# A change to a kernel

A Trainium2 kernel in raw Bass. Each change is traced through the code before it is run; then its result is given, and at the end why.

## The inputs

From the reference program:

~~~python
D_MODEL = 1024
BATCH = 1
SEQ = 1024
DEPTH = 1
GRID_W = 64
CTX_LEN = 256
MLA_HEADS = 8
QK_NOPE = 64
QK_ROPE = 32
V_HEAD = 64
Q_LORA = 384
KV_LORA = 256
Q_BLOCK = 128
ROPE_THETA = 10000.0
MLA_SCALE = (QK_NOPE + QK_ROPE) ** -0.5
M_HEADS = 4
M_DQK = 64
M_DV = 128
CHUNK = 128
N_EXPERTS = 32
TOP_K = 4
D_FF = 1024
SWIGLU_LIMIT = 7.0
SWIGLU_ALPHA = 1.702
MOE_BLOCK = 128
EPS = 1e-6
MLA_WIDTH = MLA_HEADS * V_HEAD
MLSTM_WIDTH = M_HEADS * M_DV
MIX_WIDTH = MLA_WIDTH + MLSTM_WIDTH
IN_SPLITS = (Q_LORA, KV_LORA, QK_ROPE, M_HEADS * M_DQK, M_HEADS * M_DQK, MLSTM_WIDTH, MLSTM_WIDTH, 4 * M_HEADS)
IN_WIDTH = sum(IN_SPLITS)
kernel_name = "hybrid_mla_mlstm_moe_dit_block"
_drawn_inputs = setup_inputs
def setup_inputs(seed: int = 0) -> dict:
    key = jax.random.key(seed)
    ks = jax.random.split(key, 24)
    L, D = DEPTH, D_MODEL
    nrm = lambda k, shape, scale: jax.random.normal(k, shape, jnp.float32) * scale
    gain = lambda k, shape: 1.0 + nrm(k, shape, 0.05)
    b_gates = (nrm(ks[9], (L, 4, M_HEADS), 0.3) + jnp.array([0.0, 3.0, 0.0, 3.0], jnp.float32)[None, :, None]).reshape(L, 4 * M_HEADS)
    return {
        "x": nrm(ks[0], (BATCH, SEQ, D), 1.0),
        "c": nrm(ks[1], (BATCH, D), 1.0),
        "ctx": nrm(ks[2], (BATCH, CTX_LEN, D), 1.0),
        "c_ctx": nrm(ks[3], (D,), 1.0),
        "w_mod": nrm(ks[4], (L, D, 6 * D), D ** -0.5),
        "b_mod": nrm(ks[5], (L, 6 * D), 0.01),
        "norm1_g": gain(ks[6], (L, D)),
        "w_in": nrm(ks[7], (L, D, IN_WIDTH), D ** -0.5),
        "b_gates": b_gates,
        "q_norm_g": gain(ks[8], (L, Q_LORA)),
        "w_uq": nrm(ks[10], (L, Q_LORA, MLA_HEADS * (QK_NOPE + QK_ROPE)), Q_LORA ** -0.5),
        "kv_norm_g": gain(ks[11], (L, KV_LORA)),
        "w_ukv": nrm(ks[12], (L, KV_LORA, MLA_HEADS * (QK_NOPE + V_HEAD)), KV_LORA ** -0.5),
        "m_norm_g": gain(ks[13], (L, MLSTM_WIDTH)),
        "w_out": nrm(ks[14], (L, MIX_WIDTH, D), MIX_WIDTH ** -0.5),
        "norm2_g": gain(ks[15], (L, D)),
        "router_w": nrm(ks[16], (L, D, N_EXPERTS), D ** -0.5),
        "router_b": nrm(ks[17], (L, N_EXPERTS), 0.01),
        "w_gu": nrm(ks[18], (L, N_EXPERTS, D, 2 * D_FF), D ** -0.5),
        "b_gu": nrm(ks[19], (L, N_EXPERTS, 2 * D_FF), 0.01),
        "w_down": nrm(ks[20], (L, N_EXPERTS, D_FF, D), D_FF ** -0.5),
        "b_down": nrm(ks[21], (L, N_EXPERTS, D), 0.01),
        "final_norm_g": gain(ks[22], (D,)),
    }
def setup_inputs(seed=0):
    import zlib
    import numpy as np
    out = dict(_drawn_inputs(seed))
    spreads = {}
    factors = {'q_norm_g': 6.347, 'router_b': 3.201, 'b_gu': 8.0, 'b_down': 8.0}
    for name, (base, spread) in spreads.items():
        noise = np.random.default_rng([zlib.crc32(name.encode()), seed]).standard_normal(out[name].shape)
        drawn = base * np.exp(spread * noise) if base else spread * noise
        out[name] = __import__('jax').numpy.asarray(drawn.astype(out[name].dtype))
    for name, factor in factors.items():
        out[name] = (out[name] * factor).astype(out[name].dtype)
    return out
~~~

## The kernel

This version passes the check below. Parts that the changes do not touch are left out, as marked.

~~~python
from collections import namedtuple
from contextlib import contextmanager
import numpy as np
import concourse.bass as bass
from concourse import mybir
F32 = mybir.dt.float32
F32R = mybir.dt.float32r
BF16 = mybir.dt.bfloat16
I32 = mybir.dt.int32
U32 = mybir.dt.uint32
ALU = mybir.AluOpType
ACT = mybir.ActivationFunctionType
AX = mybir.AxisListType
P = 128
D = 1024
# ... lines 16 to 22 left out
EPS = 1e-6
QL, KVL, NOPE, ROPE, VH, HEADS = 384, 256, 64, 32, 64, 8
MH, MQK, MV = 4, 64, 128
NE, TOPK, FF = 32, 4, 1024
# ... lines 27 to 37 left out
M_G1, M_SH2, M_SC2, M_G2 = (D * i for i in range(2, 6))
RELEASED = []
@contextmanager
def semaphores(nc, phase):
    taken = []
    def sem(name):
        taken.append(nc.alloc_semaphore(f"{phase}_{name}"))
        return taken[-1]
# ... lines 46 to 48 left out
    def __init__(self, eng, sem, start=0):
        self.eng, self.sem, self.start, self.n = eng, sem, start, 0
# ... lines 51 to 59 left out
    def run(self, offset, items):
        out = []
        for name, shape, dt in items:
            out.append(self.at(name, shape, dt, offset))
            size = int(np.prod(shape[1:])) * (2 if dt == BF16 else 4)
            offset += -(-size // 32) * 32
        return out, offset
def phase_modulation(nc, a, m, PS):
    WIDE = 2 * D
    with semaphores(nc, "modulation") as sem:
# ... lines 70 to 74 left out
        s_v, s_vt, s_ld = sem("vec_rows_in"), sem("vec_rows_transposed"), sem("loads_done")
# ... lines 76 to 89 left out
        with nc.Block() as block:
# ... lines 91 to 112 left out
            def _(dve):
                chain = Chain(dve, s_cd)
                dve.memset(m.eps[:, :], EPS)
# ... lines 116 to 139 left out
            def _(pe):
# ... lines 141 to 143 left out
                pe.wait_ge(s_v, 6 * 16)
# ... lines 145 to 162 left out
            def _(act):
                act.preload_act_table_set("natural_log_exp_and_others")
                bsrc = a["b_mod"][:, 0:WIDE].rearrange("l (r p) -> (l r) p", p=P)
                for x in range(2):
                    act.dma_start(vrows[16 * x:16 * x + 16, :], bsrc).then_inc(s_v, 16)
                for name, r in (("norm1_g", R_N1), ("q_norm_g", R_QN), ("kv_norm_g", R_KVN), ("m_norm_g", R_MN)):
                    src = a[name].rearrange("l (r p) -> (l r) p", p=P)
                    act.dma_start(vrows[r:r + src.shape[0], :], src).then_inc(s_v, 16)
                act.dma_start(m.bgates[:, :], a["b_gates"].to_broadcast([P, 16])).then_inc(s_ld, 16)
# ... lines 172 to 174 left out
                act.activation(cexp[:, :], PS[:, 2, 0:16], ACT.Exp, scale=-1.0).then_inc(s_exp, 1)
# ... lines 176 to 178 left out
                act.activation(st[:, 3:4], st[:, 0:1], ACT.Ln, bias=m.eps[:, 0:1], scale=1.0 / D).then_inc(s_st, 1)
                act.wait_ge(s_st, 2)
                act.activation(st[:, 4:5], st[:, 3:4], ACT.Exp, scale=-0.5).then_inc(s_st, 1)
def phase_projection(nc, a, m, PS):
# ... lines 183 to 185 left out
    with semaphores(nc, "projection") as sem:
# ... lines 187 to 196 left out
        s_oh, s_ol, s_sh, s_sl = sem("ogate_weights_hi"), sem("ogate_weights_lo"), sem("sweep_hx_hi_ready"), sem("sweep_hx_lo_ready")
# ... lines 198 to 208 left out
        (wm,), end = m.run(o_lat, [("later_wmod", [P, KD, 512], F32)])
        assert end <= m.W
        (xn, bm), end = m.run(SB0 + 4608, [("xn", [P, D], F32), ("later_bmod", [P, TX, P], F32)])
# ... lines 212 to 226 left out
        (junk, st, mraw, mrow0, mrow1), end = m.run(after_hx + 8192, [
            ("junk", [P, D], BF16), ("stats", [P, 16], F32), ("later_raw", [P, P], F32),
            ("later_row0", [P, P], F32), ("later_row1", [P, P], F32)])
        assert end <= 229344
        mrow, xt = (mrow0, mrow1), (m.x0, m.x1)
        (cqn, ckvn, krn, krt, selp, kw0, kw1), end = m.run(after_hx, [
            ("cqn", [P, QL], F32), ("ckvn", [P, KVL], F32), ("krn", [P, ROPE], F32), ("krt", [P, ROPE], F32),
            ("selp", [ROWS, 4, P], F32), ("kw0", [P, MH, MQK], F32), ("kw1", [P, MH, MQK], F32)])
        assert end <= after_hx + 8192
        (gg, gab, gln, ra, rwi, rem, rm, rws, mprev, rdec, m.qcol, m.dcol), end = m.run(m.wA_at, [
            ("gates", [P, NT, P], F32), ("gab", [P, NT, 8], F32), ("gln", [P, NT, 8], F32),
            ("ra", [ROWS, KEYS], F32), ("rwi", [ROWS, KEYS], F32), ("rem", [ROWS, KEYS], F32),
            ("rm", [ROWS, KEYS], F32), ("rws", [ROWS, KEYS], F32), ("mprev", [ROWS, NT + 1], F32), ("rdec", [ROWS, NT], F32),
            ("qcol", [P, 4, NT, 8], F32), ("dcol", [P, 4, NT], F32)])
        assert end <= m.R1
        ri, rf, rb = ra, rwi, rem
        (m.mkT,), end = m.run(m.R1, [("mkT", [P, 2, SEQ], F32)])
# ... lines 244 to 250 left out
        (cst0, cst1), end = m.run(m.R1 + 5 * 4096, [("cst0", [P, 2, MV + 1], F32), ("cst1", [P, 2, MV + 1], F32)])
# ... lines 252 to 263 left out
        def spread(sp, x):
            i, d = TC + (x - 1) // 2, (x - 1) % 2
            t, b = ORDER[d][i], x % 4
            sp.dma_start(m.rowm[b].rearrange("p h n -> p (h n)"), a["rowm"][t:t + 1, d, :].to_broadcast([P, MH * P])).then_inc(m.s_bc[b], 16)
            for e in range(2):
                sp.dma_start(m.roww[b][64 * e:64 * e + 64, :, :].rearrange("p c n -> p (c n)"),
                             a["roww"][t:t + 1, d, e, :].to_broadcast([64, 2 * P])).then_inc(m.s_bc[b], 16)
        m.spread, m.ORDER = spread, ORDER
        with nc.Block() as block:
            @block.gpsimd
            def _(pool):
# ... lines 275 to 293 left out
                for n, t, d in CTX:
# ... lines 295 to 297 left out
                    pool.tensor_tensor(m.kw[d][:, :, :], m.mk[:, t, :].rearrange("p (h n) -> p h n", h=MH),
                                       w.to_broadcast([P, MH, MQK]), ALU.mult).then_inc(s_kw, 1)
            @block.sync
            def _(sp):
                def store(u, j):
                    sp.wait_ge(s_mr, u + 1)
                    sp.dma_start(a["mod"][0:1, u * 512 + M_G1:u * 512 + M_G1 + 512].rearrange("a (g n) -> (a g) n", g=4),
# ... lines 305 to 343 left out
            def _(act):
                chain = Chain(act, s_ca)
                def rstd(ssq, out, n, signal):
                    chain.done(act.activation(st[:, 3:4], ssq, ACT.Ln, bias=m.eps[:, 0:1], scale=1.0 / n))
                    act.activation(out, st[:, 3:4], ACT.Exp, scale=-0.5).then_inc(signal, 1)
# ... lines 349 to 354 left out
                def hx_copy(t):
                    act.wait_ge(s_xT, t + 1) if t else act.wait_ge(m.s_xT0, 1)
                    sc, sh = (m.s1c, R_CSH1) if t < TC else (m.s1x, R_SH1)
                    for k in range(KD // 2):
                        ins = act.activation(hx[t][:, k, :], T[:, k * P:(k + 1) * P], ACT.Identity,
                                             scale=sc[:, k:k + 1], bias=m.cols[:, sh + k:sh + k + 1])
# ... lines 361 to 387 left out
                for t in range(NT):
# ... lines 389 to 394 left out
                    else:
                        act.wait_ge(s_kv, NT)
                        act.wait_ge(s_wO, 16 * KD)
                        for c in range(4):
                            act.activation(wOh[:, 2 * c:2 * c + 2, :], m.wO[:, 2 * c:2 * c + 2, :], ACT.Copy).then_inc(s_oh, 1)
# ... lines 400 to 404 left out
                    if x:
                        act.wait_ge(s_mu, t - TC + 1)
                        act.activation(m.mqT[:, :, (t - TC) * P:(t - TC + 1) * P], PS[:, 5, 0:2 * P].rearrange("p (c n) -> p c n", c=2),
                                       ACT.Copy, scale=MQK ** -0.5).then_inc(s_emq, 1)
# ... lines 409 to 418 left out
                for t in range(NT):
# ... lines 420 to 430 left out
                    if t == 1:
                        act.wait_ge(s_fa, 1)
                        chain.done(act.activation(gln[:, :, :], gab[:, :, :], ACT.Exp, scale=-1.0))
                        act.activation(gln[:, :, :], gln[:, :, :], ACT.Ln, bias=1.0).then_inc(s_fl, 1)
                    if t == 6:
                        for n, (r, scale) in enumerate(((rwi, -1.0), (rem, -1.0), (rws, 1.0), (rdec, 1.0))):
                            act.wait_ge(s_ex, n + 1)
                            act.activation(r[:, :], r[:, :], ACT.Exp, scale=scale).then_inc(s_exd, 1)
                    if x:
                        act.wait_ge(s_cT, t + 1)
                        for k in range(QK_):
                            ins = act.activation(m.cqT[:, k, (t - TC) * P:(t - TC + 1) * P], T[:, k * P:(k + 1) * P], ACT.Copy,
                                                 scale=m.cols[:, R_QN + k:R_QN + k + 1])
                        act.activation(m.mkT[:, 0, (t - TC) * P:(t - TC + 1) * P], T[:, QL:QL + P], ACT.Copy).then_inc(s_cTa, 1)
            @block.vector
            def _(dve):
# ... lines 447 to 481 left out
                for t in range(NT):
# ... lines 483 to 492 left out
                    else:
                        for c in range(4):
                            dve.wait_ge(s_oh, c + 1)
# ... lines 496 to 522 left out
                def gate_parts():
                    dve.wait_ge(s_evg, NT)
                    dve.wait_ge(s_cst, 1)
                    bias = m.bgates[:, :].rearrange("p (a n) -> p a n", a=1).to_broadcast([P, NT, 16])
                    gd.done(dve.tensor_tensor(m.g16[:, :, :], m.g16[:, :, :], bias, ALU.add))
# ... lines 528 to 561 left out
                def exponents():
                    mp = mprev[:, 0:NT].rearrange("p (t o) -> p t o", o=1)
                    dve.tensor_tensor(c3(rwi), c3(rm), mp.to_broadcast([ROWS, NT, P]), ALU.subtract).then_inc(s_ex, 1)
                    dve.tensor_tensor(rem[:, :], rm[:, :], rb[:, :], ALU.add).then_inc(s_ex, 1)
                    for half, e in ((0, P - 1), (32, 0)):
                        ml = c3(rm)[half:half + 32, :, e:e + 1]
                        ins = dve.tensor_tensor(c3(rws)[half:half + 32], c3(ra)[half:half + 32], ml.to_broadcast([32, NT, P]), ALU.subtract)
# ... lines 569 to 768 left out
def phase_mlstm(nc, a, m, PS):
    STEPS = [(x, TC + (x - 1) // 2, (x - 1) % 2) for x in range(1, 2 * TX + 1)]
    QA, QWI, QEM, QWS = range(4)
    UB = (4, 7)
    with semaphores(nc, "mlstm") as sem:
# ... lines 774 to 777 left out
        (m.hsum,), end = m.run(m.W, [("hsum", [P, TX, MH * MV], F32)])
        (ptt0, ptt1, ewt0, ewt1, qw0, qw1, other, small), end = m.run(end, [
            ("ptt0", [P, MH, P], F32), ("ptt1", [P, MH, P], F32), ("ewt0", [P, MH, P], F32), ("ewt1", [P, MH, P], F32),
            ("qw0", [P, 2, P], F32), ("qw1", [P, 2, P], F32), ("other", [P, MH * MV], F32), ("small", [P, 3, MH], F32)])
# ... lines 782 to 804 left out
        with nc.Block() as block:
# ... lines 806 to 816 left out
            def _(pool):
                for x, i, d in STEPS:
# ... lines 819 to 828 left out
                    pool.tensor_tensor(kw[d][:, :, :], m.mk[:, t, :].rearrange("p (h n) -> p h n", h=MH),
                                       w.to_broadcast([P, MH, MQK]), ALU.mult).then_inc(s_kw, 1)
            @block.scalar
            def _(act):
                for x, i, d in STEPS:
# ... lines 834 to 837 left out
                    for h in range(MH):
                        ins = act.activation(ewt[d][:, h, :], m.rowm[b][:, h, :], ACT.Exp, scale=-1.0,
                                             bias=m.qcol[:, QA, t, 4 * d + h:4 * d + h + 1])
# ... lines 841 to 844 left out
            def _(dve):
# ... lines 846 to 853 left out
                for x, i, d in STEPS:
# ... lines 855 to 863 left out
                    r = inv.unsqueeze(3).to_broadcast([P, 2, 2, MV])
# ... lines 865 to 914 left out
def phase_attention(nc, a, m, PS):
# ... lines 916 to 920 left out
    with semaphores(nc, "attention") as sem:
# ... lines 922 to 926 left out
        s_kh, s_kl, s_v = sem("k_hi_kept"), sem("k_lo_kept"), sem("v_kept")
# ... lines 928 to 935 left out
        items, end = m.run(base, [
            ("attnT", [P, HEADS // 2, SEQ], F32), ("qTh0", [DQ + 1, SEQ], F32R), ("qTh1", [DQ + 1, SEQ], F32R),
            ("qTl0", [DQ + 1, SEQ], F32R), ("qTl1", [DQ + 1, SEQ], F32R), ("kTl1", [DQ + 1, KEYS], F32R)])
        m.attnT, qTh0, qTh1, qTl0, qTl1, kTl1 = items
        assert end <= m.early_at
        items, end = m.run(m.early_end, [
            ("negmax", [P, NQ], F32), ("acc0", [P, HALF], F32),
            ("pairI", [P, VH], F32), ("qraw", [DQ, SEQ], F32), ("rtmp", [P, HALF], F32),
            ("msv", [P, 4, MH], F32), ("msln", [P, MH], F32)])
# ... lines 945 to 948 left out
        (kTh0, kTh1, kTl0), end = m.run(m.R1, [
            ("kTh0", [DQ + 1, KEYS], F32R), ("kTh1", [DQ + 1, KEYS], F32R), ("kTl0", [DQ + 1, KEYS], F32R)])
# ... lines 951 to 980 left out
        with nc.Block() as block:
            @block.sync
            def _(sp):
# ... lines 984 to 996 left out
                for dst, row in ((g1bc, M_G1), (s2bc, M_SC2), (sh2bc, M_SH2)):
                    sp.dma_start(dst[:, :], a["mod"][0:1, row:row + D].to_broadcast([P, D])).then_inc(s_oe, 16)
                sp.dma_start(n2bc[:, :], a["norm2_g"].to_broadcast([P, D])).then_inc(s_oe, 16)
                sp.dma_start(rbbc[:, :], a["router_b"].to_broadcast([P, NE])).then_inc(s_oe, 16)
# ... lines 1001 to 1034 left out
            def _(act):
# ... lines 1036 to 1048 left out
                def mixer_rstd(h):
# ... lines 1050 to 1053 left out
                    act.activation(msln[:, :], msv[:, 2, :], ACT.Ln, bias=m.eps[:, 0:1], scale=1.0 / MV).then_inc(s_gl, 1)
                    act.wait_ge(s_gl, h + 1)
                    act.activation(msv[:, 1, :], msln[:, :], ACT.Exp, scale=-0.5).then_inc(s_gr, 1)
                def sums_inverse(h, half):
                    act.wait_ge(s_ot, 2 * h + (half + 1))
                    act.activation(inv[0:VH, :], PS[VH:P, O0, :], ACT.Ln).then_inc(s_ls, 1)
                    act.wait_ge(s_ls, 2 * h + (half + 1))
                    act.activation(inv[0:VH, :], inv[0:VH, :], ACT.Exp, scale=-1.0).then_inc(s_rc, 1)
# ... lines 1062 to 1067 left out
                def v_copies(lo, hi):
                    for t in range(lo, hi):
                        act.wait_ge(s_vp, t + 1)
                        act.activation(vall[:, t, :, 0:VH], PS[:, T0 + t % 3, :].rearrange("p (h n) -> p h n", h=HEADS), ACT.Copy).then_inc(s_v, 1)
# ... lines 1072 to 1078 left out
                act.wait_ge(s_v, NT)
# ... lines 1080 to 1106 left out
            def _(dve):
# ... lines 1108 to 1149 left out
                def mixer_gate(h):
# ... lines 1151 to 1153 left out
                    dve.tensor_scalar(v, msv[:, 2, :], 1.0 / MV, EPS, ALU.mult, ALU.add).then_inc(s_gc, 1)
# ... lines 1155 to 1160 left out
                    c.done(dve.tensor_tensor(x3, x3, r.rearrange("p (h o) -> p h o", o=1).to_broadcast([P, MH, MV]), ALU.mult))
# ... lines 1162 to 1211 left out
            def _(pe):
# ... lines 1213 to 1229 left out
                def project_v(t):
                    if t >= 3:
                        pe.wait_ge(s_v, t - 2)
# ... lines 1233 to 1297 left out
                pe.wait_ge(s_v, NT)
# ... lines 1299 to 1326 left out
def phase_output(nc, a, m, PS):
    with semaphores(nc, "output") as sem:
        s_pad, s_bi, s_bp = sem("padding_rows_stored"), sem("expert_biases_in"), sem("expert_bias_parts")
        s_x = [sem("x_in0"), sem("x_in1")]
        s_cd, s_sel = sem("out_chain_dve"), sem("group_selector_ready")
        s_wh, s_wl = sem("w_out_hi_ready"), sem("w_out_lo_ready")
        s_tc, s_ch, s_cl = sem("mlstmT_in_psum"), sem("catT_hi_ready"), sem("catT_lo_ready")
        s_mm, s_x2 = sem("mixed_projected"), sem("residual_ready")
        s_ssq, s_xv, s_xr = sem("x2_square_sum"), sem("x2_variance"), sem("x2_rstd_raw")
        s_h2, s_th, s_tha, s_thd = sem("h2_ready"), sem("h2T_in_psum"), sem("h2T_lo_kept"), sem("h2T_hi_kept")
# ... lines 1337 to 1342 stand in the diff
        m.s_rows = s_sx + s_sh
        g1bc, s2bc, sh2bc, n2bc, rw, rbbc, x0, x1 = m.out_early
        whi, wlo = m.w_hi, m.w_lo
        (selg, part), end = m.run(m.out_early_end, [("selg", [P, NE], F32), ("part", [P, P], F32)])
        assert end <= m.W
        h2T = m.at("h2T", [P, KD, P], F32, m.W + 8 * TX * MH * MV + 4096)
        items, end = m.run(m.W + 8 * TX * MH * MV + 12288, [
            ("h20", [P, D], F32), ("h21", [P, D], F32), ("x20", [P, D], F32), ("x21", [P, D], F32), ("junk2", [P, D], F32),
            ("catTh0", [P, KD, P], F32R), ("catTh1", [P, KD, P], F32R), ("catTl0", [P, KD, P], F32R), ("catTl1", [P, KD, P], F32R),
            ("xst", [P, 8], F32)])
# ... lines 1353 to 1355 left out
        (bias_f, bhi), end = m.run(end, [("bias_f", [96, 2 * FF], F32), ("bhi", [96, BC], BF16)])
        assert end <= 193440, end
        (m.bias3, m.logits), end = m.run(BIAS_AT, [("bias3", [96, 2 * FF], BF16), ("logits", [P, TX, NE], F32)])
        assert end <= 205472, end
        m.expert_w, after_w, m.load_weights = expert_weights(a, m)
        (m.grid,), m.after_grid = m.run(after_w, [("grid", [P, GRID_W], F32)])
        (m.mx, m.ix), _ = m.run(SB0 + 512 + 224 + 64, [("mx", [P, TX, 8], F32), ("ix", [P, TX, 8], U32)])
# ... lines 1363 to 1368 stand in the diff
        with nc.Block() as block:
            @block.sync
            def _(sp):
                for g in range(3):
                    sp.dma_start(bias_f[32 * g:32 * g + 32, :], a["b_gu"].rearrange("l e n -> (l e) n")).then_inc(s_bi, 16)
# ... lines 1374 to 1378 left out
                for t in range(TX):
                    j = t % 2
                    if t == TX - 1:
                        sp.wait_ge(s_mm, TX)
                        sp.dma_start(m.grid[:, :], a["grid"][:, 0:GRID_W]).then_inc(m.s_grid, 16)
                        m.load_weights(sp, 0, 0, m.s_w[0])
                    sp.wait_ge(s_x2, t + 1)
# ... lines 1386 to 1391 stand in the diff
                    sp.wait_ge(s_h2, t + 1)
                    sp.dma_start(h2d[t], h2[j][:, :]).then_inc(s_sh[j], 16)
            @block.gpsimd
            def _(pool):
                c = Chain(pool, s_bp)
# ... lines 1397 to 1402 left out
                for lo in range(0, 2 * FF, BC):
                    cols = slice(lo, lo + BC)
                    c.done(pool.tensor_copy(bhi[:, :], bias_f[:, cols]))
                    c.done(pool.tensor_copy(m.bias3[0:32, cols], bhi[0:32, :]))
                    c.done(pool.tensor_tensor(bias_f[:, cols], bias_f[:, cols], bhi[:, :], ALU.subtract))
                    c.done(pool.tensor_copy(bhi[:, :], bias_f[:, cols]))
# ... lines 1409 to 1414 stand in the diff
                def cat_hi(t, j):
                    act.activation(catTh[j][:, 0:4, :], m.attnT[:, :, t * P:(t + 1) * P], ACT.Copy)
                    act.wait_ge(s_tc, t + 1)
                    for k in range(4):
                        ins = act.activation(catTh[j][:, 4 + k, :], PS[:, 7, k * P:(k + 1) * P], ACT.Copy, scale=m.cols[:, R_MN + k:R_MN + k + 1])
# ... lines 1420 to 1423 left out
                def square(t, j):
# ... lines 1425 to 1427 left out
                    act.activation(xst[:, 3:4], xst[:, 1:2], ACT.Ln).then_inc(s_ln, 1)
                    act.wait_ge(s_ln, t + 1)
                    act.activation(xst[:, 2:3], xst[:, 3:4], ACT.Exp, scale=-0.5).then_inc(s_xr, 1)
# ... lines 1431 to 1445 left out
            def _(dve):
# ... lines 1447 to 1465 left out
                def logits(t):
# ... lines 1467 to 1476 left out
                    ch.done(dve.tensor_tensor(m.oh[:, js, :], lanes.rearrange("p (o e) -> p o e", o=1).to_broadcast([P, TOPK, NE]),
                                              m.ixf[:, t, :].unsqueeze(2).to_broadcast([P, TOPK, NE]), ALU.is_equal))
# ... lines 1479 to 1489 left out
                def second_norm(t, j):
                    dve.wait_ge(s_ssq, t + 1)
                    dve.tensor_scalar(xst[:, 1:2], xst[:, 0:1], 1.0 / D, EPS, ALU.mult, ALU.add).then_inc(s_xv, 1)
# ... lines 1493 to 1590 left out
HIDDEN_AT = 229344 - 24576
def visit_plan():
    cap, col, visit = np.zeros(NE), np.zeros(NE), np.zeros(NE)
# ... lines 1594 to 1599 left out
    for r, place in enumerate(wide + mixed + alone + full + narrow + least + [(192, 0, 0)]):
        cap[r], col[r], visit[r] = place
    return cap, col, visit
def expert_weights(a, m):
    w, end = m.run(SB0 + 4608, [(f"w{c}", [P, 2048], F32) for c in range(NW)])
# ... lines 1605 to 1616 left out
def phase_route(nc, a, m, PS):
    TK = TX * TOPK
    with semaphores(nc, "route") as sem:
# ... lines 1620 to 1629 left out
        m.s_first = nc.alloc_semaphore("first_rows_gathered")
# ... lines 1631 to 1633 left out
        items, end = m.run(m.after_grid, [
            ("ones", [P, P], F32), ("upper", [P, P], F32),
            ("gt", [P, TX, TOPK], F32), ("gsum", [P, TX], F32),
            ("ohc", [P, TK, NE], F32), ("resets", [P, NE, TX], F32), ("gpair", [P, TX, 2, NE], F32),
            ("rank", [P, TX, NE], F32), ("tot", [P, NE, TX], F32), ("over", [P, TX, NE], F32),
            ("nb", [P, NE], F32), ("b1", [P, NE], F32), ("b0", [P, NE], F32), ("code", [P, TK], F32),
# ... lines 1640 to 1642 left out
        more, end = m.run(end, [
            ("rowsel", [P, TK, P], F32), ("colsel", [P, TK, NBLK], F32), ("pairs", [P, TK, 2, NBLK], F32),
            ("b1d", [NE, NE], F32), ("b1c", [NE, 1], F32), ("cmpT", [NE, NS], F32), ("nbi", [P, NE], I32), ("ohg", [P, TK, NE], F32),
            ("blk", [P, NE + NS], F32), ("tokf", [P, NBLK], F32), ("empty", [P, NBLK], F32),
            ("zeros", [P, NE], F32), ("key", [P, NE], F32), ("above", [P, NE, NE], F32), ("place", [P, NE], F32),
            ("plan", [NE, 2, NE], F32), ("expm", [NE, NE], F32), ("expr", [NE, 1], F32), ("visitm", [NE, NE], F32),
# ... lines 1649 to 1657 left out
        (m.tokens, m.gates, m.table, m.esel), m.free = m.run(TABLES_AT, [
            ("tokens", [P, NBLK], I32), ("gates", [P, NBLK], F32), ("table", [P, NE + NS + 1], I32), ("esel", [96, NE + NS], BF16)])
        m.gmat = m.at("gmat", [P, TX, NE], F32, m.free)
        assert m.free + 4 * TX * NE <= HIDDEN_AT
# ... lines 1662 to 1666 left out
        with nc.Block() as block:
# ... lines 1668 to 1675 left out
            def _(pool):
                gs = gt.rearrange("p t k -> p (t k)")
                pool.wait_ge(s_gs, 1)
                pool.tensor_tensor(ohg[:, :, :], oh[:, :, :], gs.unsqueeze(2).to_broadcast([P, TK, NE]), ALU.mult).then_inc(s_ohg, 1)
# ... lines 1680 to 1682 left out
                pool.tensor_tensor(first_of[:, :], tok1, tok1[:, 0:1].to_broadcast([P, TX]), ALU.subtract).then_inc(s_fn, 1)
                pool.tensor_tensor(first_no[:, :, 0], mask[:, :, 0], lane.to_broadcast([P, TX]), ALU.mult).then_inc(s_fn, 1)
# ... lines 1685 to 1697 left out
                for c in range(TX // CH):
                    n, js = TOPK * CH, slice(TOPK * CH * c, TOPK * CH * (c + 1))
                    pool.wait_ge(s_cs, c + 1)
                    pool.tensor_tensor(pairs[:, js, 1, :], colsel[:, js, :], gs[:, js].unsqueeze(2).to_broadcast([P, n, NBLK]), ALU.mult).then_inc(s_pair, 1)
            @block.scalar
            def _(act):
# ... lines 1704 to 1706 left out
                for c in range(2):
                    for t in range(TX):
                        ins = act.activation(first_sq[:, c, t, :], iota, ACT.Square, scale=-1.0, bias=first_at[:, c, t:t + 1])
                    ins.then_inc(s_sq, 1)
                for c in range(2):
                    act.wait_ge(s_sq, c + 1)
                    act.activation(first_sel[:, c, :, :], first_sq[:, c, :, :], ACT.Relu, scale=-1.0, bias=ones[:, 0:1]).then_inc(s_fs, 1)
                act.wait_ge(s_gt, 1)
                act.activation(m.gT[m.E, :, :].rearrange("p t n -> p (t n)"), PS[m.E, 4:6, :].rearrange("p b n -> p (b n)"), ACT.Copy)
                for t in range(TX):
                    js = slice(TOPK * t, TOPK * t + TOPK)
                    act.wait_ge(s_cs, t // CH + 1)
                    act.activation(pairs[:, js, 0, :], colsel[:, js, :], ACT.Copy, scale=tok1[:, t:t + 1]).then_inc(s_tp, 1)
# ... lines 1720 to 1750 left out
            def _(dve):
                chain = Chain(dve, s_cd)
                def bc(ap, shape):
                    return ap.to_broadcast(shape)
# ... lines 1755 to 1842 left out
def phase_experts(nc, a, m, PS):
# ... lines 1844 to 1847 left out
    with semaphores(nc, "experts") as sem:
        s_w = m.s_w
        s_hi, s_lo, s_used, s_gb = sem("chunk_hi_ready"), sem("chunk_lo_ready"), sem("chunks_used"), sem("g2_rows_in")
# ... lines 1851 to 1856 left out
        items, end = m.run(SB0 + 4608 + NW * 8192, [(f"wh{c}", [P, 2048], F32R) for c in range(SLOTS)] + [(f"wl{c}", [P, 2048], F32R) for c in range(SLOTS)])
        wh, wl = items[:SLOTS], items[SLOTS:]
        x_at = end
        (xTh0, xTh1, xTl0, xTl1, hid0, hid1, y1), end = m.run(x_at, [
            ("xTh0", [P, KD, P], F32R), ("xTh1", [P, KD, P], F32R), ("xTl0", [P, KD, P], F32R), ("xTl1", [P, KD, P], F32R),
            ("hid0", [P, H], F32), ("hid1", [P, H], F32), ("y1", [P, D], F32)])
        assert end <= BIAS_AT - 4096
        xTr = [m.at(f"xTr{p}", [P, KD, P // 2], F32, x_at + 4096 * p) for p in range(2)]
        (hTh0, hTh1, hTl0, hTl1), end = m.run(HIDDEN_AT, [
            ("hTh0", [P, KD, P], F32R), ("hTh1", [P, KD, P], F32R), ("hTl0", [P, KD, P], F32R), ("hTl1", [P, KD, P], F32R)])
        hTr = [m.at(f"hTr{p}", [P, KD, P // 2], F32, HIDDEN_AT + 4096 * p) for p in range(2)]
        lin = [m.at(f"lin{p}", [P, H], F32, HIDDEN_AT + 8192 + 4096 * p + 2048) for p in range(2)]
        g2bc = m.at("g2bc", [P, D], F32, end + 4096)
        (sel, idxg0, idxg1, idxs0, idxs1, gcol0, gcol1), end = m.run(m.free, [
            ("sel", [96, P], BF16), ("idxg0", [P, 1], I32), ("idxg1", [P, 1], I32), ("idxs0", [P, 1], I32), ("idxs1", [P, 1], I32),
            ("gcol0", [P, 1], F32), ("gcol1", [P, 1], F32)])
        assert end <= HIDDEN_AT
        y0 = m.at("y0", [P, D], F32, SB0 + 512)
        xg, y, hid = m.xg, (y0, y1), (hid0, hid1)
        xTh, xTl, hTh, hTl = (xTh0, xTh1), (xTl0, xTl1), (hTh0, hTh1), (hTl0, hTl1)
        idxg, idxs, gcol = (idxg0, idxg1), (idxs0, idxs1), (gcol0, gcol1)
        W0 = SB0 + 4608
        outs = m.at("outs", [P, TX, D], F32, W0)
        iota = m.at("iota", [P, D], F32, W0 + 4 * 8192)
        braw, graw = m.at("bdn_raw", [96, D], F32, HIDDEN_AT + 4096), m.at("gT_raw", [96, TX, P], F32, HIDDEN_AT + 12288)
        bparts, gparts = m.at("bdn_parts", [96, D], F32R, x_at + 4096), m.at("gT_parts", [96, TX, P], F32R, x_at + 12288)
        rows = m.at("rows", [P, TX, D], F32, W0 + 5 * 8192)
        (fgain, sqj, yh, yl, oneh, ss, var, rs, rt, lg, tokl), end = m.run(W0 + 9 * 8192, [
            ("fgain", [P, D], F32), ("sqj", [P, D], F32), ("yh", [P, D], F32R), ("yl", [P, D], F32R), ("oneh", [P, TX, P], F32R),
            ("ss", [P, TX], F32), ("var", [P, TX], F32), ("rs", [P, TX], F32), ("rt", [P, TX], F32), ("lg", [P, TX], F32), ("tokl", [P, 1], F32)])
        assert end <= W0 + NW * 8192
        gT = m.gT
        E = m.E
        s_added, s_in = sem("all_rows_added"), [sem(f"rows_in{g}") for g in range(4)]
# ... lines 1891 to 1897 stand in the diff
        wdn = [t.rearrange("p (k n) -> p k n", k=2) for t in w]
        whv, wlv, wrv = ([s.rearrange("p (k g n) -> p k g n", k=2, g=2) for s in ws] for ws in (wh, wl, w))
        def last_block(eng):
            return eng.value_load(m.table[0:1, NE + NS:NE + NS + 1], min_val=1, max_val=NX + NS - 1)
# ... lines 1902 to 1916 left out
        with nc.Block() as block:
            @block.sync
            def _(sp):
                sp.dma_start(g2bc[:, :], a["mod"][0:1, M_G2:M_G2 + D].to_broadcast([P, D])).then_inc(s_gb, 16)
# ... lines 1921 to 1941 left out
                    for c in range(NW):
                        sp.wait_ge(s_lo, (i + N_SPLIT) * NW + (c + 1))
                        m.load_weights(sp, e, c, s_w[c])
                sp.wait_ge(s_gb, 16)
# ... lines 1946 to 1953 stand in the diff
                sp.wait_ge(s_added, 1)
                for g in range(4):
                    src = a["acc"][2 * g * P:2 * (g + 1) * P, :].rearrange("(t p) d -> p t d", p=P)
                    sp.dma_start(rows[:, 2 * g:2 * g + 2, :], src).then_inc(s_in[g], 16)
                sp.wait_ge(s_lo, lo + 10)
                sp.dma_start(fgain[:, :], a["final_norm_g"].unsqueeze(0).to_broadcast([P, D])).then_inc(s_fg, 16)
# ... lines 1960 to 1965 left out
            def _(pool):
                n1 = last_block(pool)
                def gather(col, parts, read, copied):
                    pool.wait_ge(s_tp, read)
                    for p in range(parts):
                        pool.tensor_copy(idxg[p][:, :], m.tokens[:, bass.ds(col + p, 1)]).then_inc(s_pc, 1)
# ... lines 1972 to 1976 left out
                def scatter(col, rows_of, v, copied, done):
                    for p in range(len(rows_of)):
                        pool.tensor_copy(idxs[p][:, :], m.tokens[:, bass.ds(col + p, 1)]).then_inc(s_pc, 1)
# ... lines 1980 to 1986 left out
                    pool.sem_inc(s_yf, 1)
                def big(i, second):
                    gather(3 * i + 3, 2, 8 * i + 6, 6 * i + 3)
                    scatter(3 * i, (P, second), 2 * i, 6 * i + 5, 48 * i + 32)
                def small(i, n):
                    gather(3 * i + 5, 1, 8 * i + 10, 6 * i + 6)
                    scatter(3 * i + 2, (n,), 2 * i + 1, 6 * i + 7, 48 * i + 48)
                pool.sem_inc(s_yf, 1)
                gather(2, 1, 2, 1)
                with pool.Fori(0, N192) as i:
                    big(i, P // 2)
                    small(i, P)
                with pool.Fori(N192, N32) as i:
                    big(i, P)
# ... lines 2001 to 2003 left out
                    small(i, P // 2)
                big(NPAIR - 1, P)
                scatter(C_ONE - 1, (P // 2,), NV - 1, 6 * NPAIR, 48 * NPAIR)
                with pool.Fori(0, n1) as i:
# ... lines 2008 to 2021 stand in the diff
                    newton.done(pool.tensor_scalar(rt[:, col], rt[:, col], -0.5, 1.5, ALU.mult, ALU.add))
                    pool.tensor_tensor(rs[:, col], rs[:, col], rt[:, col], ALU.mult).then_inc(s_rn, 1)
            @block.tensor
            def _(pe):
# ... lines 2026 to 2041 left out
                def bias(part, j):
                    b = part.second if j else part.first
                    if part.tiles:
                        both = m.bias3.rearrange("r (g n) -> r g n", g=2)
                        n = H // part.tiles
                        for u in range(part.tiles):
                            mm = pe.matmul(PS[tile_rows(part, u), b[0], 0:2 * n], sel[:, 0:P // part.tiles], both[:, :, H * j + n * u:H * j + n * u + n],
                                           start=True, stop=False)
                    else:
                        for g in range(2):
                            mm = pe.matmul(PS[:, b[g], :], sel[:, :], m.bias3[:, FF * g + H * j:FF * g + H * j + H], start=True, stop=False)
# ... lines 2053 to 2082 left out
                def visit(v, split, parts, following, rows_in, y_before=4):
# ... lines 2084 to 2087 left out
                    bias(parts[0], 0)
                    for c in range(NW):
# ... lines 2090 to 2097 left out
                        if c == 4:
                            for part in parts:
                                mm = bias(part, 1)
# ... lines 2101 to 2105 left out
                        for part in (parts if c % 2 == 0 else parts[::-1]):
                            if c == 0 and part.n == 1:
                                pe.wait_ge(s_el, 4 * v + 2)
                                bias(part, 0)
# ... lines 2110 to 2165 left out
                pe.wait_ge(s_oh, 2)
# ... lines 2167 to 2172 left out
            def _(act):
# ... lines 2174 to 2182 left out
                def hidden_kept(half, parts, which):
                    act.wait_ge(s_tp, which)
                    for part in sorted(parts, key=lambda part: not part.tiles):
                        p, bank, ks = part.n, part.upper if half else part.lower, slice(4 * half, 4 * half + 4)
                        if part.tiles:
                            act.activation(hTr[p][:, ks, :], folded(bank, part.tiles), ACT.Copy, scale=1.0 / ALPHA).then_inc(s_eh, 1)
                        else:
                            act.activation(hTh[p][:, ks, :], turned(bank), ACT.Copy, scale=1.0 / ALPHA).then_inc(s_eh, 1)
# ... lines 2191 to 2199 left out
                split(2, 0, None)
                def silus(parts, j, before):
                    for p, part in enumerate(parts):
                        n = H // part.tiles if part.tiles else H
# ... lines 2204 to 2210 stand in the diff
                def visit(v, parts, before, following, banks, next_split, last=False):
                    def this(c):
                        split(c, v, v * NW + (c - SLOTS + 1))
                    def ahead(c):
# ... lines 2215 to 2262 left out
                    act.wait_ge(s_y, NV + n1 + (g + 2))
                    act.activation(yh[:, cols], y0[:, cols], ACT.Copy).then_inc(s_yh, 1)
                def squares(t):
                    act.wait_ge(s_sum, t + 1)
# ... lines 2267 to 2279 stand in the diff
            def _(dve):
                n1 = last_block(dve)
                def turn_kept(dst, half, parts, banks, which, scale=1.0):
                    hi, lo = dst
                    raw = sum(part.tiles > 0 for part in parts)
                    for part in parts:
                        p, ks = part.n, slice(4 * half, 4 * half + 4)
                        if not part.tiles:
                            dve.wait_ge(s_eh, which + (raw + p + 1))
                            ins = dve.scalar_tensor_tensor(out=lo[p][:, ks, :], in0=turned(banks[p]), scalar=scale, in1=hi[p][:, ks, :].bitcast(F32),
# ... lines 2290 to 2295 left out
                dve.tensor_copy(sel[:, :], m.esel[:, 0:1].to_broadcast([96, P])).then_inc(s_sel, 1)
# ... lines 2297 to 2302 left out
                dve.wait_ge(s_gb, 16)
# ... lines 2304 to 2323 left out
                def columns(parts, v, col):
                    for part in parts:
                        p = part.n
                        if part.tiles:
                            for u in range(part.tiles):
                                ins = dve.tensor_copy(gcol[p][tile_rows(part, u), :], m.gates[tile_rows(part, 0), bass.ds(col + p, 1)])
                        else:
                            ins = dve.tensor_copy(gcol[p][:, :], m.gates[:, bass.ds(col + p, 1)])
                    ins.then_inc(s_gc, 1)
                def selector(v):
                    dve.wait_ge(s_bias, v + 1)
                    dve.tensor_copy(sel[:, :], m.esel[:, bass.ds(v + 1, 1)].to_broadcast([96, P])).then_inc(s_sel, 1)
                def result(parts, v):
# ... lines 2337 to 2339 left out
                    for part in parts:
                        p, b = part.n, part.down
                        if part.tiles:
                            for u in range(part.tiles):
                                up, cols = tile_rows(part, u), tile_cols(part, u)
                                ins = dve.scalar_tensor_tensor(out=y[p][tile_rows(part, 0), cols], in0=PS[up, b[0], 0:D // part.tiles], scalar=gcol[p][up, :],
                                                               in1=g2bc[up, cols], op0=ALU.mult, op1=ALU.mult)
                        else:
                            ins = dve.scalar_tensor_tensor(out=y[p].rearrange("p (g n) -> p g n", g=2), in0=PS[:, b[0]:b[0] + 2, :], scalar=gcol[p][:, :],
                                                           in1=g2bc.rearrange("p (g n) -> p g n", g=2), op0=ALU.mult, op1=ALU.mult)
                    ins.then_inc(s_y, 1)
                def visit(v, col, parts, before, n_split, n_eh, following, banks, next_split, last=False):
# ... lines 2352 to 2369 left out
                    columns(parts, v, col)
# ... lines 2371 to 2388 left out
                def narrow(v, parts, col, before, n_split, n_eh):
# ... lines 2390 to 2395 left out
                    columns(parts, v, col)
# ... lines 2397 to 2426 left out
                dve.tensor_copy(tokl[:, :], m.tokens[:, bass.ds(n1 + C_ONE, 1)]).then_inc(s_oh, 1)
                dve.wait_ge(s_bk, 1)
                dve.tensor_tensor(bparts[NE:2 * NE, :], braw[NE:2 * NE, :], bparts[NE:2 * NE, :].bitcast(F32), ALU.subtract).then_inc(s_bk, 1)
# ... lines 2430 to 2432 left out
                dve.wait_ge(s_oh, 1)
                dve.tensor_scalar(oneh.rearrange("p t n -> p (t n)"), iota[:, :], tokl[:, 0:1], None, ALU.is_equal).then_inc(s_oh, 1)
# ... lines 2435 to 2437 left out
                for g in range(2):
                    cols = slice(512 * g, 512 * g + 512)
                    dve.scalar_tensor_tensor(out=y0[:, cols], in0=PS[:, DN + g, :], scalar=gcol0[:, :], in1=g2bc[:, cols],
# ... lines 2441 to 2447 left out
                    dve.wait_ge(s_in[t // 2], 16)
                    dve.wait_ge(s_add, t + 1)
                    dve.tensor_tensor(rows[:, t, :], rows[:, t, :], PS[:, s:s + 2, :].rearrange("p b n -> p (b n)"), ALU.add).then_inc(s_sum, 1)
                def scale(t):
# ... lines 2452 to 2458 stand in the diff
                    if t >= LAG:
                        scale(t - LAG)
                for t in range(TX - LAG, TX):
                    scale(t)
SB0 = 16512
def build_program(nc, a, last=9):
    m = Memory(nc)
    RELEASED.clear()
    a["mod"] = nc.dram_tensor("mod_dram", (1, 6 * D), F32).ap()
    a["acc"] = nc.dram_tensor("acc_dram", (SEQ + 2 * P, D), F32).ap()
# ... lines 2469 to 2474 stand in the diff
        ("cs_tab", [P, NT, ROPE], F32), ("sn_tab", [P, NT, ROPE], F32)])
    m.tabs_at = end - 2 * 4 * NT * ROPE
    assert end <= SB0 + 4608
    (m.og, m.vaug, m.mk, m.mqT, m.cqT, m.ckvT, m.g16), end = m.run(SB0 + 4608, [
# ... lines 2479 to 2492 left out
def rope_tables():
    t = np.arange(SEQ)
    row, col = (t // 64).astype(np.float32), (t % 64).astype(np.float32)
    pairs = ROPE // 4
    inv = (np.float32(10000.0) ** (-np.arange(pairs, dtype=np.float32) / np.float32(pairs))).astype(np.float32)
    ang = np.concatenate([row[:, None] * inv, col[:, None] * inv], axis=-1)
# ... lines 2499 to 2515 left out
_INS = ["x", "c", "ctx", "c_ctx", "w_mod", "b_mod", "norm1_g", "w_in", "b_gates", "q_norm_g", "w_uq", "kv_norm_g",
        "w_ukv", "m_norm_g", "w_out", "norm2_g", "router_w", "router_b", "w_gu", "b_gu", "w_down", "b_down",
        "final_norm_g"]
def kernel(**inputs):
# ... lines 2520 to 2528 left out
    for name, v in given.items():
        arrays[f"in_{name}_dram"] = v
        aps[name] = nc.dram_tensor(f"in_{name}_dram", v.shape, _mybir.dt.from_np(v.dtype), kind="ExternalInput").ap()
    aps["out"] = nc.dram_tensor("out_0_dram", (1, SEQ, D), F32, kind="ExternalOutput").ap()
# ... lines 2533 to 2535 left out
~~~

## The check

Each version is built for the chip and then run in the instruction-level simulator with its race detector on. The run must end, and the outputs must be finite and agree with the reference within bounds. A version can fail by a data race, a semaphore race, a deadlock, NaN or inf, wrong values, a read of memory that it has not written, or a refusal by the build. The simulator fills memory that was never written with NaN and refuses most reads of bytes that still belong to an earlier tile. The race detector takes semaphore waits and drains, with what follows from them, as order. Queue order serves between TensorE's matmuls and transposes, except in the row-tile case below; on another engine it does not order a compute instruction's write after an earlier compute instruction's read, whatever the distance. It also counts as data races, when nothing orders them, two engines on one PSUM bank and 32-partition quadrant, reads included; two matmuls from different row tiles of one tiling mode into one bank and quadrant; and two Pool instructions in which different Q7 cores both read or both write the same 16 partitions, the cores being counted from each operand's start partition. A wait on an engine's compute instruction covers its earlier compute instructions. Most reads of SBUF or PSUM bytes last written under another tensor's name are refused, padding included.

## Change 1, to the kernel above

~~~diff
--- before.py
+++ after.py
@@ -1337,6 +1337,8 @@
         s_lp, s_lpk, s_lg, s_lgd = sem("logit_parts_in_psum"), sem("logit_parts_kept"), sem("logits_in_psum"), sem("logits_kept")
         s_sx, s_sh = [[nc.alloc_semaphore(f"{n}_stored{j}") for j in range(2)] for n in ("x2", "h2")]
         s_z, s_ln = sem("zero_rows_set"), sem("x2_log_ready")
+        s_di, s_ds = sem("down_biases_in"), sem("down_biases_scaled")
+        m.s_bdn = nc.alloc_semaphore("scaled_down_biases_stored")
         s_mx, s_ln32, s_ohc = sem("top_values_ready"), sem("expert_numbers_in"), sem("one_hot_chain")
         m.s_grid = nc.alloc_semaphore("index_constants_in")
         m.s_w = [nc.alloc_semaphore(f"weights_in{c}") for c in range(NW)]
@@ -1363,6 +1365,7 @@
         m.oh = m.at("oh", [P, TX * TOPK, NE], F32, 193440)
         (m.mask, m.ixf, lanes), end = m.run(205472 + 5 * 4096, [("mask", [P, TX, NE], F32), ("ixf", [P, TX, TOPK], F32), ("lanes", [P, NE], F32)])
         assert end <= 229344
+        bdn, g2rows = bias_f[0:NE, 0:D], bias_f[0:NE, D:2 * D]
         xsrc = a["x"].rearrange("b (t p) d -> (b t) p d", p=P)
         acc = a["acc"].rearrange("(t p) d -> t p d", p=P)
         h2d = a["h2"].rearrange("(t p) d -> t p d", p=P)
@@ -1386,6 +1389,13 @@
                     if t + 2 < TX:
                         sp.dma_start(xt[j][:, :], xsrc[t + 2]).then_inc(s_x[j], 16)
                     sp.dma_start(acc[t], x2[j][:, :]).then_inc(s_sx[j], 16)
+                    if t == 3:
+                        sp.wait_ge(s_bp, 28)
+                        sp.dma_start(bdn, a["b_down"].rearrange("l e n -> (l e) n")).then_inc(s_di, 16)
+                        sp.dma_start(g2rows, a["mod"][0:1, M_G2:M_G2 + D].to_broadcast([NE, D])).then_inc(s_di, 16)
+                    if t == 5:
+                        sp.wait_ge(s_ds, 1)
+                        sp.dma_start(a["bdn"], bdn).then_inc(m.s_bdn, 16)
                     if t == TX - 1:
                         for c in range(1, 3):
                             m.load_weights(sp, 0, c, m.s_w[c])
@@ -1409,6 +1419,8 @@
                     c.done(pool.tensor_copy(m.bias3[32:64, cols], bhi[32:64, :]))
                     c.done(pool.tensor_tensor(bias_f[:, cols], bias_f[:, cols], bhi[:, :], ALU.subtract))
                     c.done(pool.tensor_copy(m.bias3[64:96, cols], bias_f[64:96, cols]))
+                pool.wait_ge(s_di, 32)
+                pool.tensor_tensor(bdn, bdn, g2rows, ALU.mult).then_inc(s_ds, 1)
             @block.scalar
             def _(act):
                 act.preload_act_table_set("natural_log_exp_and_others")
@@ -1891,7 +1903,7 @@
         s_out = [sem(f"out_stored{t}") for t in range(TX)]
         s_io, s_bd, s_fg = sem("token_numbers_in"), sem("down_biases_in"), sem("final_gain_in")
         s_gd, s_bk, s_gk = sem("gate_rows_in"), sem("down_bias_parts"), sem("gate_parts")
-        s_bg, s_oh = sem("scaled_down_biases"), sem("one_hot_ready")
+        s_oh = sem("one_hot_ready")
         s_yh, s_yl, s_add, s_sum = sem("y_hi_ready"), sem("y_lo_ready"), sem("additions_in_psum"), sem("rows_summed")
         s_ss, s_v, s_ln = sem("square_sum"), sem("variance"), sem("log_ready")
         s_r, s_nw, s_rn, s_o = sem("rstd_raw"), sem("rstd_chain"), sem("rstd_ready"), sem("out_ready")
@@ -1946,8 +1958,9 @@
                 lo = (n1 + N_SPLIT) * NW
                 sp.wait_ge(s_lo, lo + 5)
                 sp.dma_start(iota[:, :], a["grid"][:, GRID_W:]).then_inc(s_io, 16)
+                sp.wait_ge(m.s_bdn, 16)
                 for r in range(0, 96, NE):
-                    sp.dma_start(braw[r:r + NE, :], a["b_down"].rearrange("l e n -> (l e) n")).then_inc(s_bd, 16)
+                    sp.dma_start(braw[r:r + NE, :], a["bdn"]).then_inc(s_bd, 16)
                 for r in range(0, 96, NE):
                     sp.dma_start(graw[r:r + NE, :, :], gT[E, :, :]).then_inc(s_gd, 16)
                 sp.wait_ge(s_lo, lo + 9)
@@ -2008,14 +2021,10 @@
                     gather(i + (C_ONE + 1), 1, 4 * i + (4 * NV + 2), 2 * i + (6 * NPAIR + 1))
                     scatter(i + C_ONE, (P,), i + NV, 2 * i + (6 * NPAIR + 2), 16 * i + (48 * NPAIR + 16))
                 pool.sem_inc(s_added, 1)
-                pool.wait_ge(s_bd, 48)
-                pool.wait_ge(s_gb, 16)
-                pool.tensor_tensor(braw[:, :], braw[:, :], g2bc[0:96, :], ALU.mult).then_inc(s_bg, 1)
                 newton = Chain(pool, s_nw)
                 for t in range(TX):
                     col = slice(t, t + 1)
-                    pool.wait_ge(s_ss, t + 1)
-                    pool.tensor_scalar(var[:, col], ss[:, col], 1.0 / D, EPS, ALU.mult, ALU.add).then_inc(s_v, 1)
+                    pool.wait_ge(s_v, t + 1)
                     pool.wait_ge(s_r, t + 1)
                     newton.done(pool.tensor_tensor(rt[:, col], rs[:, col], rs[:, col], ALU.mult))
                     newton.done(pool.tensor_tensor(rt[:, col], rt[:, col], var[:, col], ALU.mult))
@@ -2204,7 +2213,7 @@
                         act.wait_ge(s_g, before + (len(parts) * j + p + 1))
                         act.activation(hid[p][:, 0:n], hid[p][:, 0:n], ACT.Silu).then_inc(s_sg, 1)
                 def bias_parts():
-                    act.wait_ge(s_bg, 1)
+                    act.wait_ge(s_bd, 48)
                     act.activation(bparts[:, :], braw[:, :], ACT.Copy).then_inc(s_bk, 1)
                     act.wait_ge(s_gd, 48)
                     act.activation(gparts[:, :, :], graw[:, :, :], ACT.Copy).then_inc(s_gk, 1)
@@ -2267,13 +2276,12 @@
                     act.activation(sqj[:, :], rows[:, t, :], ACT.Square, accum_out=ss[:, t:t + 1]).then_inc(s_ss, 1)
                 def rstd(t):
                     col = slice(t, t + 1)
-                    act.wait_ge(s_v, t + 1)
-                    act.activation(lg[:, col], var[:, col], ACT.Ln).then_inc(s_ln, 1)
+                    act.wait_ge(s_ss, t + 1)
+                    act.activation(lg[:, col], ss[:, col], ACT.Ln, bias=m.eps[:, 0:1], scale=1.0 / D).then_inc(s_ln, 1)
+                    act.activation(var[:, col], ss[:, col], ACT.Identity, bias=m.eps[:, 0:1], scale=1.0 / D).then_inc(s_v, 1)
                     act.wait_ge(s_ln, t + 1)
                     act.activation(rs[:, col], lg[:, col], ACT.Exp, scale=-0.5).then_inc(s_r, 1)
                 for t in range(TX):
-                    if t:
-                        act.wait_ge(s_ss, t)
                     squares(t)
                     rstd(t)
             @block.vector
@@ -2452,7 +2460,7 @@
                     dve.wait_ge(s_rn, t + 1)
                     dve.scalar_tensor_tensor(out=outs[:, t, :], in0=rows[:, t, :], scalar=rs[:, t:t + 1], in1=fgain[:, :],
                                              op0=ALU.mult, op1=ALU.mult).then_inc(s_o, 1)
-                LAG = 2
+                LAG = 3
                 dve.wait_ge(s_fg, 16)
                 for t in range(TX):
                     add(t)
@@ -2469,6 +2477,7 @@
     a["rowm"] = nc.dram_tensor("rowm_dram", (NT, 2, MH * P), F32).ap()
     a["roww"] = nc.dram_tensor("roww_dram", (NT, 2, 2, 2 * P), F32).ap()
     a["h2"] = nc.dram_tensor("h2_dram", (SEQ + 2 * P, D), F32).ap()
+    a["bdn"] = nc.dram_tensor("bdn_dram", (NE, D), F32).ap()
     (m.ident, m.cols, m.s1x, m.s1c, m.csilu, m.eps, m.bgates, m.cs_tab, m.sn_tab), end = m.run(SB0, [
         ("ident", [P, P], F32), ("cols", [P, N_COLS], F32), ("s1x", [P, KD], F32), ("s1c", [P, KD], F32),
         ("csilu", [P, KD, 32], F32), ("eps", [P, 1], F32), ("bgates", [P, 16], F32),
~~~

### Trace

Step 1. The hunks in order.
- Output phase: new semaphores `s_di`, `s_ds` and the unscoped `m.s_bdn`.
- `bdn` and `g2rows` name two column halves of `bias_f[0:32]`.
- sp: at t == 3, waits for `s_bp` 28 and loads `b_down` and the G2 row of `mod`; at t == 5, waits for `s_ds` and stores to `a["bdn"]`.
- pool: waits for `s_di` 32, then multiplies `bdn` by `g2rows` in place.
- Experts: `s_bg` goes; sp waits for `m.s_bdn` and fills `braw` three times from `a["bdn"]`.
- pool: the braw multiply and the variance go; a wait on `s_v` takes the place of the wait on `s_ss`.
- `bias_parts` waits for `s_bd` 48.
- `rstd` on act: `Ln` and `Identity` straight from `ss`, with `bias=m.eps[:, 0:1]`; the guard `act.wait_ge(s_ss, t)` goes.
- `LAG` becomes 3.
- `a["bdn"]`, (32, 1024) F32, is a new DRAM tensor.

Step 2. Does 28 cover the Pool split? The printed loop has seven `c.done` calls per trip: copy bhi, copy bias3[0:32], subtract, copy bhi, copy bias3[32:64], subtract, copy bias3[64:96]. Over 2048 columns, 28 means four trips with BC = 512. The value of BC and any `c.done` in lines 1397 to 1402 are left out. With 512 and none, the 28th increment belongs to the last read of `bias_f`, so the loads at t == 3 overwrite nothing still in use.

Step 3. The new multiply. Both loads raise `s_di` by 16 and only the full 32 is awaited, which the Trainium skill's DMA page requires before data counts as landed. All three operands are SBUF, F32, partitions 0 to 31, so Q7 cores 0 and 1 each work on their own 16 partitions. Columns 0:1024 and 1024:2048 are disjoint. `s_ds` 1 then orders the store. No cycle: sp blocks at t == 3 on Pool work that needs only sp's earlier loads as far as printed, and at t == 5 on Pool work that needs only the t == 3 loads.

Step 4. G2 in `mod` is now read in the output phase instead of at the start of experts. It is rows u = 6 and 7 of the projection's `store(u, j)`. Which wait covers those stores is in left-out lines, so this remains open.

Step 5. Is the `bdn` store finished before its source bytes are reused? The only printed wait on `m.s_bdn` is in experts. `bias_f` ends at or below 193440. Route's work buffers start from `m.after_grid`, but their upper end and the exact place of `bias_f` cannot be formed. A race here is possible, not shown.

Step 6. `braw` without `s_bg`. sp waits for `m.s_bdn` 16, then three 32-row loads raise `s_bd` to 48; act waits for 48 and copies 96 rows to `bparts`. DVE's `dve.wait_ge(s_bk, 1)` carries that order to its own read of `braw`. Act formerly inherited Pool's progress through `s_bg`. `bparts` at x_at + 4096 is over xTh1, which only two-part visits read; act's own waits on `s_tp` in later visits cover PE's earlier reads. The count of every remaining wait fits: nothing printed waits on `s_bg` any longer.

Step 7. The tail counts. At t = 0, `squares(0)` raises `s_ss` to 1, act waits for 1, `Ln` raises `s_ln` to 1, `Identity` raises `s_v` to 1, and `Exp` waits for `s_ln` 1 and raises `s_r` to 1. Pool waits for `s_v` 1 and `s_r` 1. At t = 4 each becomes 5, at t = 7 each becomes 8. The removed guard protected `sqj` from the next square; `act.wait_ge(s_ss, t + 1)` inside `rstd` precedes `squares(t + 1)`, so it is replaced. The value ss/D + EPS is the same as before, if `m.eps` holds EPS.

Step 8. Who last wrote `m.eps` when `rstd(0)` reads it? `dve.memset(m.eps[:, :], EPS)` wrote it in modulation. Its place: the run in `build_program` starts at SB0 with ident (512 bytes), then cols, s1x, s1c, csilu, eps, bgates and the tables, with `assert end <= SB0 + 4608`. So eps lies at or above SB0 + 512 and below SB0 + 4608. More closely, `m.mx` sits at SB0 + 512 + 224 + 64, which matches csilu's start if cols is 224 bytes; csilu takes 8 × 32 × 4 = 1024, which puts eps at SB0 + 1824.

Step 9. Does anything else hold that range? In experts, `y0 = m.at("y0", [P, D], F32, SB0 + 512)` covers SB0 + 512 to SB0 + 4608, all 128 partitions. That includes eps wherever in the run it sits. `result` writes `y[p]` over all 1024 columns on every visit but the last with p = 0, and for the last the tail writes `y0[:, cols]` for g = 0 and 1. Act's `yh` copy of `y0` shows that this happens before the rows are summed, hence before `squares(0)`. No printed line sets eps again; the replaced code used the immediate `EPS` on Pool, so nothing there read eps.

Step 10. The consequence: `act.activation(lg[:, col], ss[:, col], ACT.Ln, bias=m.eps[:, 0:1], ...)` reads four bytes per partition last written under the name `y0`. The check refuses such a read. Were it allowed, the bias would be an expert result value, not 1e-6.

Step 11. `LAG` 3: `scale(t - 3)` starts at t = 3 and the last loop runs t = 5, 6, 7, so eight rows are scaled once each. The wait in `scale(t - 3)` leads back through Pool and Act to `add(t - 3)`, which DVE issues earlier, and `rows` and `outs` have a slot per t, so nothing closes a cycle.

Step 12. Weighing. The eps read is met on every schedule at the first `rstd` of the tail. The store's reuse in step 5 and the `mod` order in step 4 would come earlier but rest on unseen lines. The forecast is a refused read of `m.eps`, whose bytes now belong to `y0`.

Verdict before the run: it reads memory that it has not written, or goes out of bounds (chance of passing: 4 in 100).

### Result

The version read memory that it had not written, or went out of bounds.

~~~text
RuntimeError: Attempt to read data for sbuf tensor eps_54 (id: 11) accessed memory that's potentially conflicting with
  - y0_8972 (line 59, 
~~~

## Trying a fix

Steps 8 to 10 found it: `eps_54` (id 11) is `m.eps`, the tensor read; `y0_8972`, with its line 59 before the cut, is the overlapping `y0`. `rstd` needs a constant whose bytes `y0` has not overwritten; a tail tile beside `tokl` supplies it. No other tail line reads `m.eps`.

~~~diff
--- before.py
+++ after.py
@@ -1894,7 +1894,8 @@
         bparts, gparts = m.at("bdn_parts", [96, D], F32R, x_at + 4096), m.at("gT_parts", [96, TX, P], F32R, x_at + 12288)
         rows = m.at("rows", [P, TX, D], F32, W0 + 5 * 8192)
-        (fgain, sqj, yh, yl, oneh, ss, var, rs, rt, lg, tokl), end = m.run(W0 + 9 * 8192, [
+        (fgain, sqj, yh, yl, oneh, ss, var, rs, rt, lg, tokl, epst), end = m.run(W0 + 9 * 8192, [
             ("fgain", [P, D], F32), ("sqj", [P, D], F32), ("yh", [P, D], F32R), ("yl", [P, D], F32R), ("oneh", [P, TX, P], F32R),
-            ("ss", [P, TX], F32), ("var", [P, TX], F32), ("rs", [P, TX], F32), ("rt", [P, TX], F32), ("lg", [P, TX], F32), ("tokl", [P, 1], F32)])
+            ("ss", [P, TX], F32), ("var", [P, TX], F32), ("rs", [P, TX], F32), ("rt", [P, TX], F32), ("lg", [P, TX], F32), ("tokl", [P, 1], F32),
+            ("epst", [P, 1], F32)])
         assert end <= W0 + NW * 8192
         gT = m.gT
@@ -2278,6 +2279,6 @@
                     col = slice(t, t + 1)
                     act.wait_ge(s_ss, t + 1)
-                    act.activation(lg[:, col], ss[:, col], ACT.Ln, bias=m.eps[:, 0:1], scale=1.0 / D).then_inc(s_ln, 1)
-                    act.activation(var[:, col], ss[:, col], ACT.Identity, bias=m.eps[:, 0:1], scale=1.0 / D).then_inc(s_v, 1)
+                    act.activation(lg[:, col], ss[:, col], ACT.Ln, bias=epst[:, 0:1], scale=1.0 / D).then_inc(s_ln, 1)
+                    act.activation(var[:, col], ss[:, col], ACT.Identity, bias=epst[:, 0:1], scale=1.0 / D).then_inc(s_v, 1)
                     act.wait_ge(s_ln, t + 1)
                     act.activation(rs[:, col], lg[:, col], ACT.Exp, scale=-0.5).then_inc(s_r, 1)
@@ -2433,4 +2434,5 @@
                 visit(n1 + NV, n1 + C_ONE, SPILL, 2 * n1 + 6 * NPAIR, n1 + N_SPLIT, 4 * n1 + (E0 + 4), None, None, False, last=True)
                 dve.wait_ge(s_lo, (n1 + N_SPLIT) * NW + NW)
+                dve.memset(epst[:, :], EPS)
                 dve.tensor_copy(tokl[:, :], m.tokens[:, bass.ds(n1 + C_ONE, 1)]).then_inc(s_oh, 1)
                 dve.wait_ge(s_bk, 1)
~~~

DVE writes `epst` before the additions; Act's wait on `s_sum` in `squares` orders both bias reads after it. The tile ends 20704 bytes past W0 + 9 * 8192, inside the third 8192-byte chunk that `tokl` already occupies, so the assert should hold. Its reuse of that chunk rests on the same left-out waits as `tokl`. The clean reuse of `tokl` favours a pass. Chance of passing: 80 in 100.

The patched version passed the check.

The pass confirms the cure: both bias reads now take a constant that DVE sets after the `y0` writes of the visits, and the change keeps all its parts. No wait is added; `squares` already waits for `s_sum`. "No other tail line reads `m.eps`" holds for printed lines only; the rest was a guess. The race feared over the `bdn` store was not reported. The patched version was not run on a chip.

## Why change 1 failed

The deciding rule is the check's: most reads of SBUF or PSUM bytes last written under another tensor's name are refused, and this bias read is one of them. By the address in step 8, which takes `cols` to be 224 bytes (`N_COLS` is not printed), eps is column 328 of `y0`; the overlap itself needs only the order of that run and `assert end <= SB0 + 4608`.

The kernel before the change was safe because its Pool line took the immediate `EPS`; the lines replaced did not read eps.

A chip would be harmed (not run): the bias would be an expert result instead of 1e-6, giving a wrong rstd, or the Ln of a negative number if the value is negative enough.

The trace in hindsight. The forecast was right. Step 9 decided it, by laying the range of `y0` over the eps address found in step 8. One detail is false: step 4 says that G2 is read in the output phase instead of at the start of experts, but experts still loads `g2bc` from `a["mod"]`, so both phases read it; the forecast does not rest on this. The recount agrees: seven `c.done` per trip, four trips for 28, eps at SB0 + 1824, eight scaled rows with `LAG` 3. Step 2 rested on the unprinted BC, step 4 on the unprinted waits for the `mod` stores, step 5 on the unprinted ends of route's buffers, and the part of step 6 on `xTh1` on unprinted visits. The doubts of steps 4 and 5 stand in lines that the patched version keeps, and its pass under the race detector shows no race there in the simulator; for the chip they remain not run.

To carry over. When a change makes a late phase read a tensor written in an early one, work out the tensor's byte range and compare it with every tensor written between that write and the new read, whether it is placed by `m.at`, as `y0` is here, or by `m.run`.
